# A change to a kernel

A Trainium2 kernel in raw Bass. Each change is traced through the code before it is run; then its result is given, and at the end why.

## The inputs

From the reference program:

~~~python
D_MODEL = 1024
BATCH = 1
SEQ = 128
DEPTH = 2
DEC_BATCH = 1
DEC_SEQ = 512
PAST_LEN = 128
GRID_W = 64
HEAD_DIM = 64
ATT_HEADS = 8
ATT_KV = 2
ATT_GROUP = ATT_HEADS // ATT_KV
WIN_HEADS = 8
WIN_KV = 2
WIN_GROUP = WIN_HEADS // WIN_KV
WINDOW = 128
Q_BLOCK = 128
ML_HEADS = 4
ML_DK = 64
ML_DV = 128
ML_CHUNK = 128
BRANCH_W = 512
N_BRANCH = 3
ROPE_THETA = 10000.0
AXIS_DIM = HEAD_DIM // 2
LN_EPS = 1e-6
RMS_EPS = 1e-6
F32 = jnp.float32
SPLIT_SIZES = (
    ATT_HEADS * HEAD_DIM, ATT_KV * HEAD_DIM, ATT_KV * HEAD_DIM, BRANCH_W,
    ML_HEADS * ML_DK, ML_HEADS * ML_DK, ML_HEADS * ML_DV, ML_HEADS * ML_DV,
    4 * ML_HEADS, BRANCH_W,
    WIN_HEADS * HEAD_DIM, WIN_KV * HEAD_DIM, WIN_KV * HEAD_DIM, BRANCH_W,
    N_BRANCH * D_MODEL,
)
N_IN = sum(SPLIT_SIZES)
kernel_name = 'hybrid_diffusion_prefix_trunk'
_drawn_inputs = setup_inputs
def setup_inputs(seed: int = 0) -> dict:
    key = jax.random.key(seed)
    ks = jax.random.split(key, 21)
    D = D_MODEL
    beta = (8.0 * DEPTH) ** -0.25
    def nrm(k, shape, scale=1.0):
        return jax.random.normal(k, shape, F32) * scale
    gate_bias_base = jnp.array([0.0, 3.0, 0.0, 3.0], F32)[None, :, None]
    return {
        'x_prompt': nrm(ks[0], (BATCH, SEQ, D)),
        'x_sample': nrm(ks[1], (DEC_BATCH, DEC_SEQ, D)),
        'cache_attn_k': nrm(ks[2], (DEC_BATCH, DEPTH, ATT_KV, PAST_LEN, HEAD_DIM)),
        'cache_attn_v': nrm(ks[3], (DEC_BATCH, DEPTH, ATT_KV, PAST_LEN, HEAD_DIM)),
        'cache_win_k': nrm(ks[4], (DEC_BATCH, DEPTH, WIN_KV, PAST_LEN, HEAD_DIM)),
        'cache_win_v': nrm(ks[5], (DEC_BATCH, DEPTH, WIN_KV, PAST_LEN, HEAD_DIM)),
        'state_mlstm_C': nrm(ks[6], (DEC_BATCH, DEPTH, 2, ML_HEADS, ML_DV, ML_DK), 0.1),
        'state_mlstm_n': nrm(ks[7], (DEC_BATCH, DEPTH, 2, ML_HEADS, ML_DK), 0.3),
        'state_mlstm_m': nrm(ks[8], (DEC_BATCH, DEPTH, 2, ML_HEADS)),
        'c': nrm(ks[9], (DEC_BATCH, D)),
        'c_ctx': nrm(ks[10], (D,)),
        'w_mod': nrm(ks[11], (DEPTH, D, 3 * D), 0.5 * D ** -0.5),
        'b_mod': nrm(ks[12], (DEPTH, 3 * D), 0.02),
        'w_in': nrm(ks[13], (DEPTH, D, N_IN), D ** -0.5),
        'qk_gain': 1.0 + nrm(ks[14], (DEPTH, 2, HEAD_DIM), 0.02),
        'sink_logit': nrm(ks[15], (DEPTH, WIN_KV, WIN_GROUP), 0.5),
        'mlstm_gate_bias': gate_bias_base + nrm(ks[16], (DEPTH, 4, ML_HEADS), 0.1),
        'w_branch': nrm(ks[17], (DEPTH, N_BRANCH, BRANCH_W, D), BRANCH_W ** -0.5),
        'w_out': nrm(ks[18], (DEPTH, D, D), beta * D ** -0.5),
        'ln_gain': 1.0 + nrm(ks[19], (DEPTH, D), 0.02),
        'ln_bias': nrm(ks[20], (DEPTH, D), 0.02),
    }
def setup_inputs(seed=0):
    import zlib
    import numpy as np
    out = dict(_drawn_inputs(seed))
    spreads = {}
    factors = {'cache_attn_k': 8.0,
     'cache_attn_v': 8.0,
     'cache_win_k': 8.0,
     'cache_win_v': 8.0,
     'state_mlstm_C': 8.0,
     'state_mlstm_n': 7.556,
     'state_mlstm_m': 7.739,
     'qk_gain': 2.736,
     'sink_logit': 64.0}
    for name, (base, spread) in spreads.items():
        noise = np.random.default_rng([zlib.crc32(name.encode()), seed]).standard_normal(out[name].shape)
        drawn = base * np.exp(spread * noise) if base else spread * noise
        out[name] = jnp.asarray(drawn.astype(out[name].dtype))
    for name, factor in factors.items():
        out[name] = (out[name] * factor).astype(out[name].dtype)
    return out
~~~

## The kernel

This version passes the check below. Parts that the changes do not touch are left out, as marked.

~~~python
from contextlib import ExitStack
import concourse.bass as bass
from concourse import mybir
F32 = mybir.dt.float32
F32R = mybir.dt.float32r
BF16 = mybir.dt.bfloat16
ALU = mybir.AluOpType
ACT = mybir.ActivationFunctionType
AX = mybir.AxisListType
P = 128
DEPTH = 2
D = 1024
KD = D // P
LT = 4
T = LT + 1
TOK = T * P
HD = 64
NH = 8
KV = 2
# ... lines 20 to 76 left out
        self.before = {}
# ... lines 78 to 95 left out
                if name is None:
                    name = ("w0", "w1")[self.turn % 2]
                    self.turn += 1
                self.slot[p] = name
                self.before[p] = self.holder.get(name)
                self.holder[name] = p
            if by_act:
                self.by_act[p] = len(self.by_act)
            self.items.append((matrix, layer if of is None else of, k, columns))
        if matrix != "mod" and part[-1] == blocks // 2 - 1:
            self.last[len(self.items) - 1] = (layer, (*key, last))
class PsumPlan:
    def __init__(self):
        self.count = [0] * 8
        self.last = [None] * 8
        self.use = {}
        self.rolling = 0
        self.layer = 0
    def take(self, key, *banks):
        key = (self.layer, key)
        before = sorted({self.last[b] for b in banks if self.last[b]})
        lead = banks[0]
        self.count[lead] += 1
        for b in banks:
            self.last[b] = (lead, self.count[lead])
        self.use[key] = (lead, self.count[lead], before)
    def roll(self, key):
        self.take(key, self.rolling % 8)
        self.rolling += 1
    def roll_pair(self, key):
        self.rolling += self.rolling % 8 == 7
        self.take(key, self.rolling % 8, self.rolling % 8 + 1)
        self.rolling += 2
LATE_CHUNKS = (((1, 0), (1, 2), (1, 1), (1, 3), (0, 4), (0, 5)), ((1, 4), (1, 5)))
MOD_AT = ((1, 4, *range(7, 29)), (2, 4, 6, 8, 10, 12, 14, 16))
OUT_SLOTS = (("A1", "A2", "M1", "M2"), ("Y1", "Y2", "w0", "w1"))
KV_SLOTS = ("T1", "T2", "A1", "A2")
Q_SLOTS = ("M1", "M2", "w0", "w1")
Z_SLOTS = ("T1", "T2", "w0", "w1")
Z_STEPS = [(c, i) for two in ((0, 1), (2, 3)) for part in ((0, 1), (2, 3)) for c in two for i in part]
Z_BANKS = (0, 2, 0, 6)
def z_turns(l, br):
    if (l, br) == (1, "A"):
        return {3: ("qT", 0, 4), 5: ("qT", 1, 6), 8: ("kT", 0, 4), 9: ("kT", 1, 5), 10: ("kT", 2, 2),
                11: ("kT", 3, 3), 12: ("kT", 4, 2), 13: ("kT", 5, 3), 14: ("qT", 2, 4), 15: ("qT", 3, 4)}
    return {2: ("kT", 0, 4), 3: ("kT", 1, 5), 4: ("kT", 2, 6), 5: ("kT", 3, 7), 6: ("kT", 4, 4),
            7: ("kT", 5, 5), 8: ("qT", 0, 4), 10: ("qT", 1, 2), 13: ("qT", 2, 2), 15: ("qT", 3, 4)}
OUT_FIRST = (0, 1, 2)
def out_calls(l):
    if l == 0:
        return [(hf, OUT_FIRST) for hf in range(2)] + [(hf, (3, 4)) for hf in range(2)]
    return [(hf, OUT_FIRST) for hf in range(2)] + [(hf, (t,)) for t in (3, 4) for hf in range(2)]
def plan_program():
    pieces, psum = Pieces(), PsumPlan()
    for l in range(DEPTH):
        psum.layer = l
        plan_layer(l, pieces, psum)
    return pieces, psum
O_BANKS = ((5, 5, 5, 5), (5, 6, 5, 2))
def late_modulation(l, psum, s):
    if s in MOD_AT[l][::4]:
        n = MOD_AT[l].index(s) // 4
        psum.take(("gmod", n), 6 + n % 2)
    if s - 2 in MOD_AT[l][3::4]:
        n = MOD_AT[l].index(s - 2) // 4
        if LATE_CHUNKS[l][n][1] < 4:
            psum.take(("gmodT", n), 6 + n % 2)
def plan_layer(l, pieces, psum):
    def add(*a, **k):
        pieces.add(l, *a, **k)
    kv_columns = [(base + NH * HD, 2 * KV * HD) for base in (COL_A, COL_C)]
    if l == 0:
        add(("kv",), "in", KD, *kv_columns)
        add(("A", "q"), "in", KD, (COL_A, HALF))
        for n in range(4):
            if n == 0:
                psum.take(("mod", 0), 7)
            for k in (2 * n, 2 * n + 1):
                psum.take(("xT", k), 5 + k % 2)
            psum.take(("modT", n), 7)
            if n < 3:
                psum.take(("mod", n + 1), 7 if n else 4)
            if n == 0:
                for t in range(T):
                    psum.take(("kv", t), t)
        for t in range(T):
            psum.roll(("A", "q", t))
    else:
        add(("kv",), "in", KD, *kv_columns, slots=KV_SLOTS, by_act=True)
        add(("A", "q"), "in", KD, (COL_A, HALF), slots=Q_SLOTS, by_act=True)
        for t in range(T):
            if t == 0:
                psum.take(("xT", 0), 4, 5)
            psum.take(("kv", t), 6 - 4 * (t % 2))
            if t + 1 < T:
                psum.take(("xT", t + 1), *((0, 1) if t % 2 == 0 else (4, 5)))
            psum.take(("A", "q", t), 7 - 4 * (t % 2))
        psum.rolling = 1
    for br in MERGE_ORDER:
        if br != "B":
            base = COL_A if br == "A" else COL_C
            for name, col in (("q", 0), ("z", NH * HD + 2 * KV * HD)):
                if (br, name) == ("A", "q"):
                    continue
                z = name == "z"
                add((br, name), "in", KD, (base + col, HALF), slots=Z_SLOTS if z else None,
                    by_act=z and br == "A", last=3 if z else T - 1)
                if not z:
                    for t in range(T):
                        psum.roll((br, name, t))
                    continue
                turns = z_turns(l, br)
                other = 2 if (l, br) == (0, "C") else 0
                for n, (c, i) in enumerate(Z_STEPS):
                    if i == 0:
                        b = Z_BANKS[c] ^ other if Z_BANKS[c] < 4 else Z_BANKS[c]
                        psum.take((br, "z", c), b, b + 1)
                    if n in turns:
                        what, t, b = turns[n]
                        b = b ^ other if b < 4 else b
                        psum.take((br, what, t), b)
            if br == "C":
                add((br, "G", 0), "in", KD, (COL_G + BRANCH[br] * D, HALF), part=(0, 1))
                for ll, c in LATE_CHUNKS[l]:
                    add(("gmod", ll, c), "mod", KD, (c * HALF, HALF), of=ll)
            for s in range(STEPS[br]):
                if s < NL:
                    psum.take((br, "S", s), *((2 * (s % 2), 2 * (s % 2) + 1) if br == "A" else (s % 3,)))
                if s == 1:
                    psum.take((br, "qT", LT), 7 if br == "A" else 5)
                if s == NL:
                    psum.take((br, "Sctx"), *((0, 1) if br == "A" else (6, 7)))
                p = s - PT_AFTER
                if 0 <= p < NL:
                    psum.take((br, "PT", p), (4 if br == "A" else 3) + p % 2)
                    if br == "A" and p % 4 == 0:
                        psum.take((br, "P5", p // 4), 6)
                if br == "C":
                    late_modulation(l, psum, s)
                v = s - PV_AFTER[br]
                if 0 <= v < NL and v % (2 * LT) == 0:
                    psum.take((br, "O", v // (2 * LT)), 7 if br == "A" else O_BANKS[l][v // (2 * LT)])
        else:
            for name, col in (("qk", 0), ("gates", None), ("v", 512), ("T", None), ("o", 1024)):
                if name == "gates":
                    psum.roll(("B", "gates", 0))
                    psum.roll(("B", "gates", 1))
                elif name == "T":
                    for t in range(T):
                        psum.roll(("B", "qkT", t))
                    psum.roll(("B", "C0T"))
                else:
                    add(("B", name), "in", KD, (COL_B + col, HALF))
                    for t in range(T):
                        psum.roll(("B", name, t))
            psum.take(("B", "cols"), 7)
            psum.take(("B", "wcb"), 4 if l == 0 else 5)
            add(("B", "z"), "in", KD, (COL_B + COL_B_GATES + 4 * MH - COL_B, HALF))
            items = 0
            for n, slot in enumerate(SLOTS):
                if n < T:
                    psum.take(("B", "z", n), n)
                for item in slot:
                    psum.take(("B", *item), 5 + items % 3)
                    items += 1
            psum.take(("B", "ST", 0), 6, 7)
            for c in range(T):
                if c + 1 < T:
                    psum.take(("B", "ST", c + 1), *((0, 1) if c == 0 else (4, 5) if c % 2 == 0 else (6, 7)))
                for d in range(2):
                    b = 4 if (c, d) == (0, 0) else 2 * d
                    psum.take(("B", "ND", c, d), b, b + 1)
# ... lines 268 to 298 left out
def trunk_kernel(nc, x_prompt, x_sample, cache_attn_k, cache_attn_v, cache_win_k, cache_win_v,
# ... lines 300 to 306 left out
    with ctx:
# ... lines 308 to 408 left out
        qT = at("qT", [P, NH, TOK], F32R, arena + 46592)
        kT = at("kT", [P, KV, 2, TOK + P], F32R, arena + 67072)
# ... lines 411 to 697 left out
        def _(pool):
# ... lines 699 to 707 left out
            def edge_rows(l):
                wait_full(pool, ("C", "kT", T))
# ... lines 710 to 813 left out
        def _(pe):
# ... lines 815 to 822 left out
            for l in range(DEPTH):
# ... lines 824 to 961 left out
                def attention(br):
# ... lines 963 to 966 left out
                    def turned(what, t):
                        if what == "kT":
                            pe.wait_ge(k_ready[l], bi * (T + 1) + t + 1)
                            transpose_blocks((br, "kT", t), lambda v: ks[:, t, v, :, :].rearrange("p a d -> p (a d)"), KV)
                        else:
                            if br == "C" and t == LT:
                                wait_done(pe, (br, "q", t))
                            else:
                                pe.wait_ge(pre_done[l], bi * T + t + 1)
                            transpose_blocks((br, "qT", t), lambda j: tokq[:, t, 0, 2 * j:2 * j + 2, :]
                                             .rearrange("p a d -> p (a d)"), NH // 2)
                    def gate_path():
                        first, turns = pieces.first[l, (br, "z")], z_turns(l, br)
                        for n, (c, i) in enumerate(Z_STEPS):
# ... lines 981 to 998 left out
                            if n in turns:
                                turned(*turns[n][:2])
                    gate_path()
                    for t in range(T + 1):
                        wait_done(pe, (br, "kT", t))
                    q_seen = set()
                    def query_turned(t):
                        if t not in q_seen:
                            wait_done(pe, (br, "qT", t))
                            q_seen.add(t)
                    def scores_context():
# ... lines 1010 to 1012 left out
                        for h in range(NH):
                            kv = h // (NH // KV)
                            for a in range(2):
                                mm = pe.matmul(pb[:, b + h // 4, tile_cols(h % 4)], qT[:, h, tile_cols(LT)],
                                               kT[:, kv, a, tile_cols(SLOT[LT])], start=(a == 0), stop=(a == 1))
                        mm.then_inc(*full((br, "Sctx")))
                    def scores(s):
# ... lines 1020 to 1025 left out
                        q = qT[:, h, tile_cols(t)]
                        if br == "A":
                            for a in range(2):
                                for i in range(2):
                                    mm = pe.matmul(pb[:, b + i, 0:320], q, kT[:, kv, a, i * 320:(i + 1) * 320],
# ... lines 1031 to 1035 left out
                        for a in range(2):
                            mm = pe.matmul(pb[:, b, 0:n], q, kT[:, kv, a, at:at + n], start=(a == 0), stop=(a == 1))
# ... lines 1038 to 1069 left out
                                           kv_of[:, LT, 1, kv * HD:(kv + 1) * HD], pTc[:, h, :],
                                           start=True, stop=True)
                        mm.then_inc(*full((br, "Octx")))
                    def values(v):
                        g, part = v // 4, v % 4
                        j, hh = g // 2, g % 2
                        key = (br, "O", j)
                        if part == 0:
                            if hh == 0:
                                acquire(key)
                            if br == "A":
                                wait_done(pe, (br, "P5", g))
                            wait_done(pe, (br, "PT", 4 * g + 3))
                        if br == "A":
                            parts, last = ((T, 0, 1), (), (2, 3), ())[part], (2, 3)
                        elif l == 0:
                            parts, last = ((T, 0, 1, 2), (), (), ())[part], (0, 2)
                        else:
                            parts, last = ((T, 0), (), (1, 2), ())[part], (2, 2)
                        for i in parts:
                            lo, hi = 0, 2
                            if br == "A":
                                b, place_of = i, SLOT[i]
                            else:
                                b = T if i == T else i + hh
                                place_of = SLOT[b] - hh
                                if b < T:
                                    lo = max(b - 1 - 2 * hh, 0)
                                    hi = min(b + 2 - 2 * hh, 2)
                            for e in range(2):
                                h = 2 * j + e
                                kv, r = h // (NH // KV), slice(e * HD, (e + 1) * HD)
                                vs = slice(kv * HD, (kv + 1) * HD)
                                v_of = cached[:, bi, 1, vs] if b == T else kv_of[:, b, 1, vs]
                                mm = pe.matmul(pb[r, bank_of(key), (2 * hh + lo) * P:(2 * hh + hi) * P], v_of,
                                               pT[:, g % 2, place_of, 2 * e + lo:2 * e + hi, :]
                                               .rearrange("p u q -> p (u q)"),
                                               start=(b == T), stop=((part, i) == last))
                        if part == last[0]:
                            mm.then_inc(*(full(key) if hh else (pv_group[l], 1)))
                    for s in range(STEPS[br]):
                        if s < NL:
                            scores(s)
                        if s == 1:
                            turned("qT", LT)
                        if s == NL:
                            scores_context()
                        if 0 <= s - PT_AFTER < NL:
                            probs_T(s - PT_AFTER)
                        if br == "C":
                            late_step(s)
                        if 0 <= s - PV_AFTER[br] < NL:
                            values(s - PV_AFTER[br])
                    def context(i, t):
                        if (i, t) == (0, T - 1):
                            probs_context()
                        if (i, t) == (1, T - 1):
                            values_context()
                    return context
                def half(b):
                    return slice(b * HD, (b + 1) * HD)
                def mlstm():
                    w = DV + 1
                    project(("B", "qk"))
                    pe.wait_ge(gw_ready[l], 1)
                    for i, cs in enumerate((slice(0, TOK // 2), slice(TOK // 2, TOK))):
                        acquire(("B", "gates", i))
                        for k in range(KD):
                            for a in range(2):
                                mm = pe.matmul(pb[:, bank_of(("B", "gates", i)), 0:cs.stop - cs.start],
                                               gw[:, 0, k, :], act_T[:, a, k, cs],
                                               start=(k == 0 and a == 0), stop=(k == KD - 1 and a == 1))
                        mm.then_inc(*full(("B", "gates", i)))
                    project(("B", "v"))
                    for t in range(T):
                        wait_done(pe, ("B", "qk", t))
                        transpose_blocks(("B", "qkT", t), lambda i: tokqk[:, t, i // 2, tile_cols(i % 2)], 4)
                    transpose_blocks(("B", "C0T"), lambda i: C0[:, i // 2, 2 * (i % 2):2 * (i % 2) + 2, :]
                                     .rearrange("v h d -> v (h d)"), 4)
                    project(("B", "o"))
                    def columns():
                        pe.wait_ge(rows_act[l], 4)
                        acquire(("B", "cols"))
                        acquire(("B", "wcb"))
                        for t in range(T):
                            b = bank_of(("B", "cols") if t < LT else ("B", "wcb"))
                            for i, r in enumerate((rw, rb, rf)):
# ... lines 1157 to 1330 left out
        def _(act):
# ... lines 1332 to 1344 left out
            for l in range(DEPTH):
# ... lines 1346 to 1385 left out
                def attention(br):
# ... lines 1387 to 1399 left out
                    def turned(what, t):
                        wait_full(act, (br, what, t))
                        if what == "kT":
                            src = bank((br, "kT", t))[:, 0:KV * P].rearrange("p (v q) -> p v q", v=KV)
                            for a in range(2):
                                for e in range(2):
                                    ins = act.copy(kT[e * HD:(e + 1) * HD, :, a, tile_cols(SLOT[t])],
                                                   src[a * HD:(a + 1) * HD])
                            ins.then_inc(*done((br, "kT", t)))
                        else:
                            src = bank((br, "qT", t)).rearrange("p (j q) -> p j q", q=P)
                            for e in range(2):
                                half = slice(e * HD, (e + 1) * HD)
                                ins = act.copy(qT[half, e::2, tile_cols(t)], src[half])
                            ins.then_inc(q_hi[l], 1)
# ... lines 1415 to 1424 left out
                    if (l, br) == (1, "A"):
                        k_rounded()
                        turned("qT", 0)
                        gate_tanh(0)
                        turned("qT", 1)
                        gate_tanh(1)
                        for t in range(5):
                            turned("kT", t)
                        turned("kT", 5)
                        gate_tanh(2)
                        turned("qT", 2)
                        gate_tanh(3)
                        turned("qT", 3)
                    else:
# ... lines 1439 to 1446 left out
                        turned("kT", 0)
                        turned("kT", 1)
                        turned("kT", 2)
                        gate_tanh(0)
                        turned("kT", 3)
                        turned("kT", 4)
                        gate_tanh(1)
                        turned("kT", 5)
                        turned("qT", 0)
                        turned("qT", 1)
                        gate_tanh(2)
                        turned("qT", 2)
                        gate_tanh(3)
                        turned("qT", 3)
# ... lines 1461 to 1479 left out
                            act.activation(p, p, ACT.Exp, bias=nm[:, o], scale=-1.0,
                                           accum_out=lsum[:, o]).then_inc(exp_done, 1)
                            return
                        act.wait_ge(nm_ready[l], s + 1)
                        if s >= 3:
                            wait_full(act, (br, "PT", s - 3))
                            if (s - 3) % 4 == 3:
                                wait_full(act, (br, "P5", (s - 3) // 4))
                        b = bank_of((br, "S", s))
                        act.activation(probs(br, s).rearrange("p (a n) -> p a n", a=2), pb[:, b:b + 2, 0:320], ACT.Exp,
                                       bias=nm[:, o], accum_out=lsum[:, o]).then_inc(*done((br, "S", s)))
                    def evacuate_context():
                        for i in range(2):
                            key = (br, "PTctx", i)
                            wait_full(act, key)
                            act.copy(pTc[:, 4 * i:4 * i + 4, :], bank(key).rearrange("p (h q) -> p h q", q=P))\
                                .then_inc(*done(key))
                    def evacuate_PT(s):
                        h, t = UNITS[s]
                        g, u = s // 4, s % 4
                        key = (br, "PT", s)
                        blocks = key_blocks(br, t)
                        src = bank(key).rearrange("p (b q) -> p b q", q=P)
                        if u == 0 and g >= 2:
                            if g % 2:
                                wait_full(act, (br, "O", (g - 2) // 2))
                            else:
                                act.wait_ge(pv_group[l], bi * (GROUPS // 2) + (g - 2) // 2 + 1)
                        dst = pT[:, g % 2, :, u, :]
                        if br == "A":
                            if u == 3:
                                fifth = (br, "P5", g)
                                wait_full(act, fifth)
                                act.copy(pT[:, g % 2, LT, :, :].rearrange("p u q -> p (u q)"), bank(fifth))\
                                    .then_inc(*done(fifth))
                            wait_full(act, key)
                            act.copy(dst[:, 0:LT, :], src).then_inc(*done(key))
                        else:
                            wait_full(act, key)
                            i0 = SLOT[blocks[0]] - (t >= 2)
# ... lines 1520 to 1535 stand in the diff
                        v = s - PV_AFTER[br] - 1
                        if 0 < v <= NL and v % (2 * LT) == 0:
                            j = v // (2 * LT) - 1
                            wait_done(act, (br, "O", j))
                            act.copy(yT[:, 0, j, 0:HALF], ytmp[:, :]).then_inc(y_hi[l], 1)
                    evacuate_context()
                    wait_done(act, (br, "Octx"))
                    act.copy(yT[:, 0, :, HALF:TOK], ytmp[:, :].rearrange("p (j q) -> p j q", j=4))\
                        .then_inc(y_hi[l], 1)
                def mlstm():
                    for t in range(T):
                        wait_full(act, ("B", "qk", t))
                        src = bank(("B", "qk", t))
                        act.copy(tokqk[:, t, 0, :], src[:, 0:256])
                        act.mul(tokqk[:, t, 1, :], src[:, 256:512], SCALE).then_inc(*done(("B", "qk", t)))
                    act.wait_ge(rows_dve[l], 1)
                    act.activation(r1[0:GR, :], r1[0:GR, :], ACT.Exp).then_inc(rows_act[l], 1)
                    act.wait_ge(rows_act[l], 1)
                    act.activation(r1[0:GR, :], r1[0:GR, :], ACT.Ln, bias=1.0).then_inc(rows_act[l], 1)
                    for t in range(T):
                        wait_full(act, ("B", "v", t))
                        act.copy(v1[:, t, :, 0:DV], bank(("B", "v", t)).rearrange("p (h d) -> p h d", h=MH))\
                            .then_inc(*done(("B", "v", t)))
                    for t in range(T):
                        wait_full(act, ("B", "qkT", t))
                        src = bank(("B", "qkT", t)).rearrange("p (a j q) -> p a j q", a=2, j=2)
                        act.copy(qTm[:, :, tile_cols(t)], src[:, 0])
                        act.copy(kTm[:, :, tile_cols(t)], src[:, 1]).then_inc(*done(("B", "qkT", t)))
                    act.wait_ge(rows_dve[l], 2)
                    act.copy(RX[0:GR, :], rg[0:GR, :]).then_inc(rx_hi[l], 1)
                    act.activation(r1[0:GR, :], r1[0:GR, :], ACT.Exp, scale=-1.0)
                    act.activation(rb[0:GR, :], rb[0:GR, :], ACT.Exp, scale=-1.0).then_inc(rows_act[l], 1)
                    act.activation(rf[0:GR, :], rf[0:GR, :], ACT.Exp).then_inc(rows_act[l], 1)
                    act.wait_ge(rows_act[l], 3)
                    act.copy(R1X[0:GR, :], r1[0:GR, 0:HALF]).then_inc(rx_hi[l], 1)
                    for t in range(T):
                        wait_full(act, ("B", "o", t))
                        act.activation(zo[:, t, :], bank(("B", "o", t)), ACT.Tanh, scale=0.5)\
                            .then_inc(*done(("B", "o", t)))
                    def decay(m):
                        wait_done(act, ("B", "GB", m))
# ... lines 1577 to 1686 left out
        def _(dve):
# ... lines 1688 to 1704 left out
            for l in range(DEPTH):
# ... lines 1706 to 1857 left out
                def q_lo(br, t):
                    bi, _ = branch(br)
                    dve.wait_ge(q_hi[here[0]], bi * T + t + 1)
                    src = bank((br, "qT", t)).rearrange("p (j q) -> p j q", q=P)
                    for e in range(2):
                        half, other = (slice(a * HD, (a + 1) * HD) for a in (e, 1 - e))
                        ins = dve.tensor_tensor(qT[other, e::2, tile_cols(t)], src[half],
                                                qT[half, e::2, tile_cols(t)].bitcast(F32), ALU.subtract)
                    ins.then_inc(*done((br, "qT", t)))
# ... lines 1867 to 1875 left out
                        ins = dve.tensor_tensor(to[:, :, a::2, :], sn[:, :, a::2, :], g4[:, 1 - a::2, :].unsqueeze(1)
                                                .to_broadcast([P, LT, 2, 16]), ALU.mult)
                    step(ins)
                def attention(br):
                    bi, kv_of = branch(br)
                    if br == "C":
                        step(dve.tensor_scalar(sink[:, 1, :], sink[:, 0, :], -1.0, None, ALU.mult))
                    def gate_z(c):
                        dve.wait_ge(z_tanh[l], 4 * bi + c + 1)
                        b = bank_of((br, "z", c))
                        z = zT[:, c, :].rearrange("p (a n) -> p a n", a=2)
                        dve.scalar_tensor_tensor(out=z, in0=z, scalar=1.0, in1=pb[:, b:b + 2, 0:320],
                                                 op0=ALU.add, op1=ALU.mult).then_inc(*done((br, "z", c)))
                    if (l, br) == (1, "A"):
                        dve.wait_ge(pre_done[l], 4)
                        k_path(br)
                        dve.wait_ge(k_done[l], 1)
                        q_squares(4)
                        q_lo(br, 0)
                        k_lo(br)
                        q_lo(br, 1)
                        gate_z(0)
                        gate_z(1)
                        q_path(br, 4)
                    else:
                        if br == "A":
                            k_squares()
                            q_gains(l)
                        k_path(br)
                        k_lo(br)
                        if br == "A":
                            for t in range(T):
                                q_squares(t)
                        q_path(br, 0)
                        q_path(br, 1)
                        q_path(br, 2)
                        gate_z(0)
                        q_path(br, 3)
                        gate_z(1)
                        q_path(br, 4)
# ... lines 1916 to 1924 stand in the diff
                        b = bank_of(key)
                        src = pb[:, b:b + 2, :].rearrange("p b (h n) -> p (b h) n", n=P)
                        if br == "A":
                            dve.tensor_reduce(nmc[:, 0, :], src, AX.X, ALU.max, negate=True).then_inc(nm_ready[l], 1)
                            return
                        step(dve.tensor_reduce(nmc[:, 1, :], src, AX.X, ALU.max, negate=True))
                        step(dve.tensor_tensor(nmc[:, 0, :], nmc[:, 1, :], sink[:, 1, :], ALU.min))
                        dve.tensor_tensor(sexpc[:, 0, :], sink[:, 0, :], nmc[:, 0, :], ALU.add).then_inc(nm_ready[l], 1)
                    def normalise_context():
                        wait_done(dve, (br, "Sctx"))
                        total = lsumc[:, :]
                        if br == "C":
                            total = rdenc[:, 1, :]
                            step(dve.tensor_tensor(total, lsumc[:, :], sexpc[:, 1, :], ALU.add))
                        step(dve.reciprocal(rdenc[:, 0, :], total))
                        dve.tensor_tensor(prc[:, :, :], prc[:, :, :],
                                          rdenc[:, 0, :].unsqueeze(2).to_broadcast([P, NH, P]), ALU.mult)\
                            .then_inc(p_ready[l], 1)
                    def maximum(s):
                        h, t = UNITS[s]
                        n = len(key_blocks(br, t)) * P
                        wait_full(dve, (br, "S", s))
                        b = bank_of((br, "S", s))
                        o = slice(s % 4, s % 4 + 1)
                        if br == "A":
                            dve.tensor_reduce(nm[:, o], pb[:, b:b + 2, 0:320], AX.XY, ALU.max, negate=True)\
                                .then_inc(nm_ready[l], 1)
                            return
                        if s == 0:
                            dve.wait_ge(edges_ready, 4 * (l + 1))
                        if s >= 4:
                            wait_full(dve, (br, "PT", s - 4))
                        dve.tensor_tensor_reduce(out=probs(br, s)[:, 0:n], in0=pb[:, b, 0:n], in1=edge_row(t), scale=-1.0,
                                                 scalar=sink[:, 1, h:h + 1], op0=ALU.add, op1=ALU.min,
                                                 accum_out=nm[:, o]).then_inc(*done((br, "S", s)))
                    def normalise(s):
                        h, t = UNITS[s]
                        n = len(key_blocks(br, t)) * P
                        o = slice(s % 4, s % 4 + 1)
                        if br == "C":
                            dve.wait_ge(exp_done, l * NL + s + 1)
# ... lines 1966 to 1974 left out
                        dve.scalar_tensor_tensor(out=ytmp[:, :].rearrange("p (j q) -> p j q", j=4),
                                                 in0=bank(key).rearrange("p (j q) -> p j q", j=4), scalar=0.5,
                                                 in1=zT[:, :, HALF:TOK], op0=ALU.mult, op1=ALU.mult)\
                            .then_inc(*done(key))
                    def y_lo_context():
                        dve.wait_ge(y_hi[l], bi * T + T)
                        dve.tensor_tensor(yT[:, 1, :, HALF:TOK], ytmp[:, :].rearrange("p (j q) -> p j q", j=4),
                                          yT[:, 0, :, HALF:TOK].bitcast(F32), ALU.subtract).then_inc(y_ready[l], 1)
                    def gate_out(j):
                        key = (br, "O", j)
                        wait_full(dve, key)
                        if bi * T + j:
                            dve.wait_ge(y_ready[l], bi * T + j)
                        dve.scalar_tensor_tensor(out=ytmp[:, :], in0=bank(key), scalar=0.5, in1=zT[:, j, 0:HALF],
                                                 op0=ALU.mult, op1=ALU.mult).then_inc(*done(key))
                    def y_lo(j):
                        dve.wait_ge(y_hi[l], bi * T + j + 1)
                        cs = slice(0, HALF)
                        dve.tensor_tensor(yT[:, 1, j, cs], ytmp[:, :], yT[:, 0, j, cs].bitcast(F32), ALU.subtract)\
                            .then_inc(y_ready[l], 1)
                    def late_step(s):
                        chunks = LATE_CHUNKS[l]
                        if s - 1 in MOD_AT[l][3::4]:
                            n = MOD_AT[l].index(s - 1) // 4
                            if n >= 2:
                                wait_full(dve, ("gmodT", n - 2))
                            elif l:
                                dve.wait_ge(gate_in, 16 * 16 * l)
                            take_row(("gmod", n), n)
                        if s - 3 in MOD_AT[l][3::4]:
                            n = MOD_AT[l].index(s - 3) // 4
                            if chunks[n][1] < 4:
                                take_columns(("gmodT", n), chunks[n][1])
                    for s in range(STEPS[br]):
                        v = s - PV_AFTER[br]
                        if 0 <= v < NL and (v + 1) % (2 * LT) == 0:
                            gate_out((v + 1) // (2 * LT) - 1)
                        if s < NL:
                            maximum(s)
                        if br == "C":
# ... lines 2015 to 2021 stand in the diff
                        if s == NL + PV_AFTER[br] + 1:
                            normalise_context()
                        if 2 < v <= NL + 2 and (v - 2) % (2 * LT) == 0:
                            y_lo((v - 2) // (2 * LT) - 1)
                    gate_context()
                    y_lo_context()
                def mlstm():
                    wait_full(dve, ("C", "BR", 1, T - 1))
                    step(dve.memset(gw[:, 0, :, :].rearrange("p k n -> p (k n)").bitcast(F32), 0.0))
                    for d in range(2):
                        for g in range(2):
                            o = 64 * g + ROW0[d]
                            ins = dve.tensor_copy(gw[:, 0, :, o:o + MH], gwraw[:, :, (2 * d + g) * MH:(2 * d + g + 1) * MH])
                    step(ins)
                    for d in range(2):
                        for g in range(2):
                            o = 64 * g + ROW0[d]
                            ins = dve.tensor_tensor(gw[:, 0, :, o + MH:o + 2 * MH],
                                                    gwraw[:, :, (2 * d + g) * MH:(2 * d + g + 1) * MH],
                                                    gw[:, 0, :, o:o + MH].bitcast(F32), ALU.subtract)
                    ins.then_inc(gw_ready[l], 1)
                    dve.memset(v1[:, :, :, DV:DV + 1], 1.0)
                    dve.memset(RX[:, :].bitcast(F32), 0.0)
                    dve.memset(R1X[:, :].bitcast(F32), 0.0)
                    dve.memset(rb[0:GR, :], 0.0)
                    step(dve.memset(rg[0:GR, :], 0.0))
                    for i, cs in enumerate((slice(0, TOK // 2), slice(TOK // 2, TOK))):
                        wait_full(dve, ("B", "gates", i))
                        b, n = bank_of(("B", "gates", i)), cs.stop - cs.start
                        step(dve.stream_shuffle(r1[:, cs], pb[:, b, 0:n], [(q + MH) % 32 for q in range(32)]))
                        dve.scalar_tensor_tensor(out=rw[0:GR, cs], in0=pb[0:GR, b, 0:n], scalar=gbias[0:GR, 0:1],
                                                 in1=r1[0:GR, cs], op0=ALU.add, op1=ALU.add)
                        dve.scalar_tensor_tensor(out=rf[0:GR, cs], in0=pb[64:64 + GR, b, 0:n],
                                                 scalar=gbias[64:64 + GR, 0:1], in1=r1[64:64 + GR, cs],
                                                 op0=ALU.add, op1=ALU.add).then_inc(*done(("B", "gates", i)))
                    wait_done(dve, ("B", "gates", 1))
                    dve.scalar_tensor_tensor(out=r1[0:GR, :], in0=rf[0:GR, :], scalar=-1.0, in1=rf[0:GR, :],
                                             op0=ALU.mult, op1=ALU.min)\
                        .then_inc(rows_dve[l], 1)
                    dve.wait_ge(rows_act[l], 2)
# ... lines 2062 to 2157 left out
                    def gate_z(t):
                        dve.wait_ge(z_tanh[l], 8 + t + 1)
                        z = ztmp[:, t % 2, :]
                        dve.scalar_tensor_tensor(out=z, in0=z, scalar=1.0, in1=bank(("B", "z", t)),
                                                 op0=ALU.add, op1=ALU.mult).then_inc(*done(("B", "z", t)))
# ... lines 2163 to 2167 left out
                    for n, slot in enumerate(SLOTS):
# ... lines 2169 to 2171 left out
                        if t >= 0:
                            gate_z(t)
# ... lines 2174 to 2458 left out
~~~

## The check

Each version is built for the chip and then run in the instruction-level simulator with its race detector on. The run must end, and the outputs must be finite and agree with the reference within bounds. A version can fail by a data race, a semaphore race, a deadlock, NaN or inf, wrong values, a read of memory that it has not written, or a refusal by the build. The simulator fills memory that was never written with NaN and refuses most reads of bytes that still belong to an earlier tile. The race detector takes semaphore waits and drains, with what follows from them, as order. Queue order serves between TensorE's matmuls and transposes, except in the row-tile case below; on another engine it does not order a compute instruction's write after an earlier compute instruction's read, whatever the distance. It also counts as data races, when nothing orders them, two engines on one PSUM bank and 32-partition quadrant, reads included; two matmuls from different row tiles of one tiling mode into one bank and quadrant; and two Pool instructions in which different Q7 cores both read or both write the same 16 partitions, the cores being counted from each operand's start partition. A wait on an engine's compute instruction covers its earlier compute instructions. Most reads of SBUF or PSUM bytes last written under another tensor's name are refused, padding included.

## Change 1, to the kernel above

~~~diff
--- before.py
+++ after.py
@@ -1520,16 +1520,16 @@
                             act.copy(dst[:, i0:i0 + len(blocks), :], src[:, 0:len(blocks), :]).then_inc(*done(key))
                     for s in range(STEPS[br]):
                         if br == "C":
-                            if s == 1:
-                                turned("qT", LT)
                             if s < NL:
                                 exponent(s)
+                            if s == 3:
+                                turned("qT", LT)
                         if 0 <= s - PT_AFTER < NL:
                             evacuate_PT(s - PT_AFTER)
                         if br == "A":
                             if s < NL:
                                 exponent(s)
-                            if s == 1:
+                            if s == 3:
                                 turned("qT", LT)
                         if s in (NL + PT_AFTER, NL + PT_AFTER + 1):
                             exponent_context(s - NL - PT_AFTER)
@@ -1916,9 +1916,6 @@
                         q_lo(br, 0)
                         q_lo(br, 1)
                     gate_z(2)
-                    q_lo(br, 2)
-                    gate_z(3)
-                    q_lo(br, 3)
                     def maximum_context():
                         key = (br, "Sctx")
                         wait_full(dve, key)
@@ -2015,7 +2012,11 @@
                             late_step(s)
                         if 1 <= s < NL + 1:
                             normalise(s - 1)
-                        if s == 2:
+                        if s == 0:
+                            gate_z(3)
+                        if s in (1, 2):
+                            q_lo(br, s + 1)
+                        if s == 4:
                             q_lo(br, LT)
                         if s == NL:
                             maximum_context()
~~~

### Trace

1. The diff, hunk by hunk.
 - ACT, attention loop, branch C: `turned("qT", LT)` moves from before `exponent(1)` to after `exponent(3)`. It touches qT tile 4, the PSUM use (br,"qT",4) and `q_hi[l]`.
 - ACT, branch A: the same call moves from s == 1 to s == 3, still after `exponent(s)`.
 - DVE, before the loop: `q_lo(br, 2)`, `gate_z(3)` and `q_lo(br, 3)` are removed. They touch qT tiles 2 and 3, zT chunk 3 and the done increments of (br,"qT",2), (br,"z",3) and (br,"qT",3).
 - DVE, in the loop: `gate_z(3)` runs at s == 0, `q_lo(br, 2)` at s == 1, `q_lo(br, 3)` at s == 2 and `q_lo(br, LT)` at s == 4, all after `maximum(s)` and `normalise(s - 1)`.

2. ACT move, value counts. `turned` ends with `ins.then_inc(q_hi[l], 1)`, and `q_lo` has `dve.wait_ge(q_hi[here[0]], bi * T + t + 1)`. ACT still turns tiles 0, 1, 2, 3 and then 4, so tile 4 brings the count to bi*5 + 5. DVE waits for that value at s == 4, while ACT produces it after `exponent(3)`. `exponent(3)` in A needs nm_ready from `maximum(3)`, which precedes DVE's s == 4. This handoff closes on its own.

3. ACT move, PSUM. PE issues the tile 4 transposes at s == 1 into bank 7 (A) or 5 (C). In A the next use of bank 7 is ("A","O",0), whose taker waits for `q_lo(A, 4)`. Its place depends on PV_AFTER, which is left out. Nothing printed makes this the first stall.

4. `gate_z(3)` moved. In A the uses of banks 6 and 7 after z chunk 3 are P5 (6) and (A,"qT",4) (7). PE takes bank 7 in `if s == 1: turned("qT", LT)`, after `scores(1)`. DVE gives z 3 back after `maximum(0)`, which needs only S 0. If S 0 can be issued, z 3 is released before PE needs it. No cycle arises from this part alone.

5. `q_lo(2)` moved. Question: does anything PE issues before S 1 depend on the done of (br,"qT",2)? The plan decides. Z_STEPS expands as n = 0..7: (0,0)(0,1)(1,0)(1,1)(0,2)(0,3)(1,2)(1,3), and n = 8..15: (2,0)(2,1)(3,0)(3,1)(2,2)(2,3)(3,2)(3,3).
 - For (l, br) = (0, A), `other` is 0, and `z_turns` gives 8: qT 0 in bank 4, 10: qT 1 in bank 2, 13: qT 2 in bank 2, 15: qT 3 in bank 4.
 - z 0 takes banks 0,1 at n = 0, z 1 takes 2,3 at n = 2, z 2 takes 0,1 at n = 8 and z 3 takes 6,7 at n = 10.
 - After these steps the last user of bank 2 is qT 2, of bank 0 is z 2 and of bank 4 is qT 3.

6. The loop for (0, A), first trips. `psum.take((br, "S", s), *((2 * (s % 2), 2 * (s % 2) + 1)...` gives S 0 banks 0,1 and S 1 banks 2,3.
 - S 0: the users before it are z 2 and whatever last had bank 1 (also z 2). `gate_z(2)` stays before the loop. S 0 needs qT tile 0 and, by the unit grouping in `values` (two heads, two query tiles), no tile 2 or 3. S 0 is issued, `maximum(0)` runs, then `gate_z(3)`.
 - S 1: `before = sorted({self.last[b] for b in banks if self.last[b]})` contains the entry of qT 2 on bank 2. The done of that entry is the last line of `q_lo`: `ins.then_inc(*done((br, "qT", t)))`. PE cannot take banks 2,3 until `q_lo(A, 2)` finishes.
 - DVE at s == 1 first runs `maximum(1)`, whose first act is `wait_full(dve, (br, "S", s))` with s = 1. Only after it comes `if s in (1, 2): q_lo(br, s + 1)`.
 - PE waits for `q_lo(2)`, and DVE waits for S 1. This is a closed cycle. The old code ran `q_lo(br, 2)` before the loop, which released bank 2 in time.

7. Could another increment release the taker of S 1? Done values are counted per lead bank, and the plan's next use with lead 2 after qT 2 is S 1 itself. Its done follows `exponent(1)`, which needs `maximum(1)`. No other increment supplies the missing count. The acquire inside `scores` (lines 1020 to 1025) is left out; the plan records the predecessor for this purpose. Without such a wait S 1 would overwrite bank 2 under the reader, which the passing version's check would also have had to accept.

8. (0, C), same question. `other` is 2, so banks below 4 are flipped: z 2 uses banks 2,3, and qT 1 and qT 2 use bank 0. S uses `s % 3`, so S 0 takes bank 0, last used by qT 2. PE at S 0 waits for `q_lo(C, 2)`, which on DVE sits behind `maximum(0)` and `maximum(1)`. `maximum(0)` waits for S 0. The cycle closes even earlier here, so whichever branch MERGE_ORDER puts first, layer 0 stalls in it.

9. (1, A). `z_turns` gives 14: ("qT", 2, 4) and 15: ("qT", 3, 4), both in bank 4. The turn of tile 3 in `gate_path()` takes bank 4 after qT 2, while `q_lo(2)` now needs S 0 and S 1, which PE issues only after `gate_path()`. Another cycle, never reached.

10. (1, C). `other` is 0, qT 2 is in bank 2, and S 0, S 1, S 2 use banks 0, 1, 2. S 2 waits for `q_lo(2)`, which DVE runs at s == 1 before `maximum(2)`. This case resolves, so the new order suits a bank map that only this branch has.

11. `q_lo(3)` moved. qT 3 is in bank 4. In A, PT 0 takes bank 4, and in C, PT 1 does. Tile 3 is used by S only from the second group (s = 5), and `query_turned(3)` waits for its done there. DVE releases it at s == 2. By the grouping this closes, with PT_AFTER left out. It does not matter once step 6 has stopped the kernel.

12. Data hazards in the moved DVE work. `q_lo` reads qT high halves after the q_hi wait and writes the other halves. PE reads a tile only after `wait_done(pe, (br, "qT", t))`, so a late `q_lo` delays rather than races. `gate_z(3)` waits for `z_tanh` at 4*bi + 4, which ACT gives before its loop through `gate_tanh(3)`. No new race precedes the stall.

13. Weighing. The certain fault is the one in layer 0: for A, S 1 needs bank 2 back from qT 2; for C, S 0 needs bank 0 back from qT 2. In both, the release stands behind a `maximum` that waits for that very S. It depends on no timing. Only the acquire line is unseen, and the plan's predecessor record supports it. The expected result is a deadlock in the first attention branch of layer 0.

Verdict before the run: it deadlocks (chance of passing: 4 in 100).

### Result

The version deadlocked.

~~~text
DeadlockException: Deadlock detected!
simulate(): machine quiescent with 25 timeline(s) still parked — deadlock:
  core 0 I-11162: parked on SemWait { wait: SyncWait { sync_type: semaphore, id: 204, ant_name: Some("nm_ready0"), wait_mode: sem_ge_imm, wait_value: Some(2), wait_reg: None }, receive_overhead_ns: 8 }
  core 0 I-13114: parked on SemWait { wait: SyncWait { sync_type: semaphore, id: 102, ant_name: Some("bank_full2"), wait_mode: sem_ge_imm, wait_value: Some(6), wait_reg: None }, receive_overhead_ns: 7 }
[cut]
~~~

## Trying a fix

Step 6. `nm_ready0` at 2 is `exponent(1)` waiting for `maximum(1)`; `bank_full2` at 6 is that maximum waiting for S 1, the sixth use led by bank 2. Restoring only `q_lo(br, 2)` before the loop also mends the cycles in steps 8 and 9.

~~~diff
--- before.py
+++ after.py
@@ -1917,4 +1917,5 @@
                         q_lo(br, 1)
                     gate_z(2)
+                    q_lo(br, 2)
                     def maximum_context():
                         key = (br, "Sctx")
@@ -2015,6 +2016,6 @@
                         if s == 0:
                             gate_z(3)
-                        if s in (1, 2):
-                            q_lo(br, s + 1)
+                        if s == 2:
+                            q_lo(br, 3)
                         if s == 4:
                             q_lo(br, LT)
~~~

Tile 2 now returns bank 2, 0 or 4 before any maximum can block. `gate_z(3)`, tile 3 and the context tile stay deferred. The remaining risk is PT 0 in bank 4 for A: it needs tile 3 back at s == 2, which closes if `PT_AFTER` is at least 2 but deadlocks at 1. The left-out value is likely 2 or 3, since `exponent(3)` waits for PT 0. Each `q_hi` count keeps its order. Chance of passing: 86 in 100.

The patched version passed the check.

The run confirms that restoring `q_lo(br, 2)` is enough; the patched version was not run on a chip. It cures the fault and gives up the deferral of tile 2; the other moves stay. Calling S 1 the sixth use assumes branch A first, which is likely. "since `exponent(3)` waits for PT 0" does not give 2 or 3: at 4 the printed order of A still closes, because S 4 needs only `exponent(2)` to return banks 0 and 1 before PE issues PT 0. The range was a guess. `z_turns`, giving qT 2 another bank, is another place.

## Why change 1 failed

The rule comes from the code. The plan counts uses per lead bank, and `before` records the previous users of a bank, which must be given back first. The acquire that enforces this in `scores` is not printed. In the passing kernel the same bank map was safe because `q_lo(br, 2)` ran before the loop. A chip would hang too: the Trainium skill's page on debugging hangs names unsatisfiable semaphore waits as a cause.

The trace in hindsight. The forecast of a deadlock was right, and step 6 decided it. The message shows DVE and ACT waiting; the wait of PE is not in the printed part.

Step 2 is incomplete: `exponent(3)` also waits for PT 0 through `if s >= 3`. Steps 6 and 7 rest on the unseen acquire in `scores`. Step 7's closing remark about what the check would have had to accept is a guess. Steps 3 and 11 lean on `PV_AFTER`, `PT_AFTER` and `UNITS`, which are left out.

The runs bear out the branch A cycle. The cycles of step 8 (layer 0, C) and step 9 (layer 1, A) were never reached in the failing version. The patched version removes both by giving qT 2 back before the loop in every layer and branch. Its pass also shows that the later `gate_z(3)`, `q_lo(br, 3)` and `q_lo(br, LT)` need no change.

To carry over. When the read that gives back a PSUM bank is moved into a loop, look up in the bank plan who takes that bank next, and check that the moved read does not stand behind a wait for that same taker, or for anything that can only come after the taker, in every layer and branch.
